# A change to a kernel

A Trainium2 kernel in raw Bass. Each change is traced through the code before it is run; then its result is given, and at the end why.

## The inputs

From the reference program:

~~~python
D_MODEL = 1024
BATCH = 1
SEQ = 512
DEPTH = 1
MIX_WIDTH = D_MODEL
MOBA_HEADS = 4
MOBA_WIDTH = MIX_WIDTH // 4
MOBA_DH = MOBA_WIDTH // MOBA_HEADS
MOBA_BLOCK = 256
MOBA_TOPK = 3
MOBA_Q_CHUNK = 16
MLSTM_HEADS = 4
MLSTM_WIDTH = MIX_WIDTH // 2
MLSTM_DV = MLSTM_WIDTH // MLSTM_HEADS
MLSTM_DQK = MLSTM_DV // 2
MLSTM_CHUNK = 64
MLSTM_CONV = 4
NSA_HEADS = 4
NSA_WIDTH = MIX_WIDTH - MOBA_WIDTH - MLSTM_WIDTH
NSA_DH = NSA_WIDTH // NSA_HEADS
NSA_CMP_LEN = 32
NSA_CMP_STRIDE = 16
NSA_CMP_HIDDEN = 256
NSA_SEL_BLOCK = 64
NSA_TOPN = 8
NSA_WINDOW = 512
NSA_Q_CHUNK = 64
D_FF = 4 * D_MODEL
NORM_EPS = 1e-6
NEG_INF = -1e30
IN_SPLITS = (
    MOBA_WIDTH, MOBA_WIDTH, MOBA_WIDTH,
    MLSTM_HEADS * MLSTM_DQK, MLSTM_HEADS * MLSTM_DQK,
    MLSTM_WIDTH, MLSTM_WIDTH,
    MLSTM_HEADS, MLSTM_HEADS,
    NSA_WIDTH,
    NSA_DH, NSA_DH, NSA_DH, NSA_DH, NSA_DH, NSA_DH,
    3 * NSA_HEADS,
)
D_IN = sum(IN_SPLITS)
kernel_name = 'hybrid_moba_mlstm_nsa_trunk'
def setup_inputs(seed: int = 0) -> dict:
    key = jax.random.key(seed)
    ks = jax.random.split(key, 14)
    f32 = jnp.float32
    def normal(k, shape, scale):
        return jax.random.normal(k, shape, f32) * scale
    qk_width = 2 * MLSTM_HEADS * MLSTM_DQK
    i_bias = normal(ks[5], (DEPTH, MLSTM_HEADS), 0.1)
    f_bias = jnp.linspace(3.0, 6.0, MLSTM_HEADS, dtype=f32)[None, :] + normal(ks[6], (DEPTH, MLSTM_HEADS), 0.1)
    return {
        'x': normal(ks[0], (BATCH, SEQ, D_MODEL), 1.0),
        'norm_g': 1.0 + normal(ks[1], (DEPTH, 4, D_MODEL), 0.02),
        'w_in': normal(ks[2], (DEPTH, D_MODEL, D_IN), D_MODEL ** -0.5),
        'mlstm_conv_w': normal(ks[3], (DEPTH, MLSTM_CONV, qk_width), MLSTM_CONV ** -0.5),
        'mlstm_conv_b': normal(ks[4], (DEPTH, qk_width), 0.02),
        'mlstm_gate_b': jnp.stack([i_bias, f_bias], axis=1),
        'nsa_cmp_pe': normal(ks[7], (DEPTH, 2, NSA_CMP_LEN, NSA_DH), 0.02),
        'nsa_cmp_w1': normal(ks[8], (DEPTH, 2, NSA_CMP_LEN * NSA_DH, NSA_CMP_HIDDEN), (NSA_CMP_LEN * NSA_DH) ** -0.5),
        'nsa_cmp_w2': normal(ks[9], (DEPTH, 2, NSA_CMP_HIDDEN, NSA_DH), NSA_CMP_HIDDEN ** -0.5),
        'head_g': 1.0 + normal(ks[10], (DEPTH, MIX_WIDTH), 0.02),
        'w_out': normal(ks[11], (DEPTH, MIX_WIDTH, D_MODEL), MIX_WIDTH ** -0.5),
        'w_mlp1': normal(ks[12], (DEPTH, D_MODEL, D_FF), D_MODEL ** -0.5),
        'w_mlp2': normal(ks[13], (DEPTH, D_FF, D_MODEL), D_FF ** -0.5),
    }
def setup_inputs(seed=0):
    import zlib
    import numpy as np
    out = dict(_drawn_inputs(seed))
    spreads = {}
    factors = {'mlstm_conv_b': 7.032, 'nsa_cmp_pe': 5.116, 'head_g': 3.844}
    for name, (base, spread) in spreads.items():
        noise = np.random.default_rng([zlib.crc32(name.encode()), seed]).standard_normal(out[name].shape)
        drawn = base * np.exp(spread * noise) if base else spread * noise
        out[name] = jnp.asarray(drawn.astype(out[name].dtype))
    for name, factor in factors.items():
        out[name] = (out[name] * factor).astype(out[name].dtype)
    return out
~~~

## The kernel

This version passes the check below. Parts that the changes do not touch are left out, as marked.

~~~python
from contextlib import ExitStack
import concourse.bass as bass
from concourse import mybir
ALU = mybir.AluOpType
ACT = mybir.ActivationFunctionType
AX = mybir.AxisListType
F32 = mybir.dt.float32
F32R = mybir.dt.float32r
BF16 = mybir.dt.bfloat16
I32 = mybir.dt.int32
P = 128
SEQ = 512
D = 1024
NT = SEQ // P
NC = D // P
DH = 64
DV = 128
HEADS = 4
# ... lines 19 to 23 left out
NP_ = NCMP + 1
# ... lines 25 to 29 left out
C_B, C_LQ, C_LK, C_LO, C_KVS, C_NQ, C_LV, C_MQ, C_MK, C_CMP, C_WO, C_MLP = 0, 2, 3, 4, 6, 7, 8, 10, 11, 12, 16, 20
FB = 4
NB = FF // P // FB
J_B, J_CONV, J_LO, J_LI, J_LF, J_KV, J_KS, J_NQ, J_GC, J_LV, J_MQ, J_MK, J_MB, J_H = (
# ... lines 34 to 45 left out
ML_UNITS = [(p, i) for p in range(2) for i in range(NT)]
ML_BANK = [2, 0]
S_BANK = [2, 3, 0, 1, 7]
O_BANK = [6, 6, 6, 6, 6, 7]
# ... lines 50 to 93 left out
def build(nc, x, norm_g, w_in, conv_w, conv_b, gate_b, cmp_pe, cmp_w1, cmp_w2, head_g, w_out, w1, w2, out):
    ctx = ExitStack()
    with ctx:
        base = (nc.sbuf_base + 63) // 64 * 64
        cursor = [base]
        def at(name, shape, dt, offset):
            return nc.alloc_sbuf_tensor_at(name, shape, dt, offset=offset)
        def put(name, shape, dt):
            size = 2 if dt == BF16 else 4
            for d in shape[1:]:
                size *= d
            size = (size + 63) // 64 * 64
            cursor[0] += size
            return at(name, shape, dt, cursor[0] - size)
# ... lines 108 to 115 left out
        nq_st = at("nq_st", [P, HEADS, SEQ], F32R, o_xt + 20480)
# ... lines 117 to 122 left out
        stat = put("stat", [P, 256], F32)
# ... lines 124 to 127 left out
        vis = put("vis", [P, NT], F32)
        rows = put("rows", [28, P], F32)
        cols = put("cols", [P, 28], F32)
        pe_rows = put("pe_rows", [CMP_LEN, P], F32)
        gb = put("gb", [HEADS, 2], F32)
        w2k = put("w2k", [P, 2, 2, DH], F32)
        w2v = put("w2v", [P, 2, DH], F32)
        peT = put("peT", [P, CMP_LEN], F32)
        junkb = put("junkb", [P, DV], F32)
        wide = put("wide", [P, 48], F32)
        fold = put("fold", [P, NP_], F32)
# ... lines 139 to 144 stand in the diff
        o_cg = cursor[0]
        cg = put("cg", [P, 4, 2, 2 * NP_], F32)
        hsb = at("hsb", [P, 2, CMP_HID], F32, o_cg)
        sel = at("sel", [HEADS, HEADS, P], F32R, o_cg)
        o_a = cursor[0]
        lv1 = at("lv1", [P, NT, HEADS, DV + 1], F32, o_a)
# ... lines 151 to 154 left out
        o_m = o_a + 32896
        mqT = at("mqT", [P, 2, SEQ], F32, o_m)
        mkT = at("mkT", [P, 2, SEQ], F32, o_m + 4096)
        nqT = at("nqT", [P, 2, SEQ], F32, o_m + 8192)
        gain_b = at("gain_b", [P, D], F32, o_m + 8192)
        mq_lo, mk_lo = at("mq_lo", [P, 2, SEQ], F32R, o_m), at("mk_lo", [P, 2, SEQ], F32R, o_m + 4096)
        nk_lo = at("nk_lo", [P, 2, SEQ], F32R, o_m + 12288)
# ... lines 162 to 170 stand in the diff
        oT = at("oT", [P, SEQ], F32, o_p + 6144)
        blk = at("blk", [P, CMP_LEN, NP_], F32, o_p + 8192)
        raw += [at("raw2", [P, CHUNK], F32, o_p), at("raw3", [P, CHUNK], F32, o_m + 22848)]
        work = at("work", [P, SEQ], F32, o_p + 8192)
        ysq = at("ysq", [P, SEQ], F32, o_p + 10240)
        junk = at("junk", [P, D], F32, o_p + 8192)
        o_r = o_p + 12288
        g_row = at("g_row", [HEADS, 3, SEQ], F32, o_r)
        m_split = at("m_split", [HEADS, 2, SEQ], F32R, o_r)
        nq_lo = at("nq_lo", [P, 2, SEQ], F32R, o_r)
        mk_st = [at("mk_st0", [P, 2, SEQ], F32R, o_m + 8192), at("mk_st1", [P, 2, SEQ], F32R, o_r)]
# ... lines 182 to 199 left out
        ps = ctx.enter_context(nc.psum_tensor("ps", [P, 8, 512], F32))
        SS_X, SS_ML, SS_NSA, SS_MB, SS_O, SS_X1, SS_Y = 0, 4, 20, 36, 52, 56, 60
        R_X, R_ML, R_NSA, R_MB, R_O, R_X1, R_Y = 68, 72, 88, 104, 120, 124, 128
        NMAX, RSUM, WK, ROOT = 132, 180, 228, 244
        BASE = 4
        def half_rows(m):
            return slice(DH * m, DH * m + DH)
# ... lines 207 to 222 left out
        nq_hi, nq_lo_ready, nk_hi, nk_lo_ready = (sem(n) for n in ("nq_hi", "nq_lo_ready", "nk_hi", "nk_lo_ready"))
# ... lines 224 to 237 left out
        job_done = sem("job_done")
        read_v, read_a = sem("read_v"), sem("read_a")
# ... lines 240 to 247 left out
        w_exp, w_ready = sem("w_exp"), sem("w_ready")
# ... lines 249 to 252 left out
        ml_s, ml_p, ml_o, ml_used, ml_ss = sem("ml_s"), sem("ml_p"), sem("ml_o"), sem("ml_used"), sem("ml_ss")
        ml_rn, nsa_rn, ml_y, nsa_y, moba_y = (sem(n) for n in ("ml_rn", "nsa_rn", "ml_y", "nsa_y", "moba_y"))
# ... lines 255 to 268 left out
        def reads(n):
            return (read_v if READER[n] == "v" else read_a), READER[:n + 1].count(READER[n])
# ... lines 271 to 344 left out
        def _(sp):
            def load_chunk(c):
# ... lines 347 to 350 left out
                elif C_WO <= c < C_WO + RAW:
                    sp.wait_ge(cmp_used, c - C_WO + 1)
# ... lines 353 to 372 left out
            sp.dma_start(gain_a[:], norm_g[0, 0:1, :].to_broadcast([P, D])).then_inc(gain0_in, 16)
# ... lines 374 to 386 left out
                sp.dma_start(w2k[:, :, s, :], cmp_w2[0, 0].rearrange("(t p) d -> p t d", p=P)).then_inc(small_in, 16)
            sp.dma_start(w2v[:], cmp_w2[0, 1].rearrange("(t p) d -> p t d", p=P)).then_inc(small_in, 16)
            for c in CHUNK_ORDER[3:]:
# ... lines 390 to 395 stand in the diff
                        sp.dma_start(nq_st[half_rows(1 - m), h, :].bitcast(F32), nq_lo[half_rows(m), p, :].bitcast(F32)).then_inc(nq_in, 16)
                load_chunk(c)
            def load_up(q):
# ... lines 399 to 416 left out
            for kind, h in MB_ORDER:
                p, m = divmod(h, 2)
                if kind == "k":
                    sp.wait_ge(mk_hi, h + 1)
                    sp.dma_start(mk_st[p][half_rows(1 - m), m, :].bitcast(F32),
                                 mk_st[p][half_rows(m), m, :].bitcast(F32)).then_inc(mk_in[p], 16)
                    if m == 1:
                        sp.wait_ge(mk_lo_ready, 2 * p + 2)
                        for e in range(2):
                            sp.dma_start(mk_low(p, e)[half_rows(1 - e), :].bitcast(F32),
                                         mk_low(p, e)[half_rows(e), :].bitcast(F32)).then_inc(ml_in[p], 16)
                else:
                    sp.wait_ge(mq_lo_ready, h + 1)
                    sp.dma_start(mq_st[half_rows(1 - m), h, :].bitcast(F32),
                                 mq_lo[half_rows(m), p, :].bitcast(F32)).then_inc(mq_in[p], 16)
            load_up(0)
            sp.wait_ge(s_done, 2 * NU)
            sp.dma_start(gain_b[:], norm_g[0, 2:3, :].to_broadcast([P, D])).then_inc(gain2_in, 16)
# ... lines 435 to 444 left out
            sp.dma_start(gain_a[:], norm_g[0, 3:4, :].to_broadcast([P, D])).then_inc(gain3_in, 16)
# ... lines 446 to 454 left out
        def _(pool):
# ... lines 456 to 478 left out
            def low_half(c):
                pool.wait_ge(hi_done, split_no(c) + 1)
                n, r = size(c), ring_slot(c)
                n0 = n // 2 if c in SHARED else 0
                nc.gpsimd.tensor_tensor(ring_l[r][:, n0:n], raw[c % RAW][:, n0:n], ring_h[r][:, n0:n].bitcast(F32),
                                        ALU.subtract).then_inc(lo_done, 1)
# ... lines 485 to 490 stand in the diff
                                                   fill=0.0, base=0, pattern=[[1, P]], channel_multiplier=-1)
                last.then_inc(w_ready, 1)
            low_half(C_WO)
            low_half(C_WO + 1)
            def moba_low(n):
                kind, h = MB_ORDER[n]
                p, m = divmod(h, 2)
                r = half_rows(m)
                if kind == "k":
# ... lines 500 to 503 left out
                    nc.gpsimd.tensor_tensor(mk_low(p, m)[r, :], mkT[r, p, :], mk_st[p][r, m, :].bitcast(F32), ALU.subtract
                                            ).then_inc(mk_lo_ready, 1)
                    pool.wait_ge(mk_lo_ready, h + 1)
                else:
                    pool.wait_ge(mq_hi, h + 1)
                    nc.gpsimd.tensor_tensor(mq_lo[r, p, :], mqT[r, p, :], mq_st[r, h, :].bitcast(F32), ALU.subtract
                                            ).then_inc(mq_lo_ready, 1)
                    pool.wait_ge(mq_lo_ready, h + 1)
            pool.wait_ge(lo_done, split_no(C_WO) + 2)
            for n in range(2):
# ... lines 514 to 523 stand in the diff
            low_half(C_WO + 2)
            low_half(C_WO + 3)
            pool.wait_ge(nsa_rn, 1)
            rn = stat[:, R_NSA:R_NSA + 16].rearrange("p (t h o) -> p t h o", h=HEADS, o=1).to_broadcast([P, NT, HEADS, DH])
            yn = y[:, :, 768:1024].rearrange("p t (h d) -> p t h d", h=HEADS)
            nc.gpsimd.tensor_tensor(yn, yn, rn, ALU.mult).then_inc(nsa_y, 1)
            for n in POOL_SLOTS:
# ... lines 531 to 535 left out
                nc.gpsimd.tensor_tensor(slot(ring_l, n), slot_source(n), slot(ring_h, n).bitcast(F32),
                                        ALU.subtract).then_inc(lo_done, 1)
            pool.wait_ge(gain3_in, 16)
            for t in range(NT):
                pool.wait_ge(acc_ready, PER_STRASSEN * LAST + 2 * t + 1)
                nc.gpsimd.tensor_tensor(yg[:, t, :], y[:, t, 0:512], gain_a[:, 0:512], ALU.mult).then_inc(yg_ready, 1)
        @block.scalar
        def _(act):
            def high_half(c):
                act.wait_ge(raw_in[c % RAW], raw_full(c))
                if c == C_WO + 3:
                    act.wait_ge(ml_o, len(ML_UNITS))
# ... lines 548 to 550 left out
                nc.scalar.activation(ring_h[r][:, 0:n], raw[c % RAW][:, 0:n], ACT.Copy).then_inc(hi_done, 1)
# ... lines 552 to 556 left out
            def x_root(t):
                act.wait_ge(x_in[t], 16)
                nc.scalar.activation(junk[:], xres[:, t, :], ACT.Square,
                                     accum_out=stat[:, SS_X + t:SS_X + t + 1]).then_inc(x_sq, 1)
                act.wait_ge(x_sq, t + 1)
                root(SS_X + t, ROOT + t)
            def x_high(t):
                act.wait_ge(xt_done, t + 1)
                for b in range(2):
                    nc.scalar.activation(xT_h[:, 4 * b:4 * b + 4, t * P:(t + 1) * P],
                                         ps[:, 2 * t + b, :].rearrange("p (c q) -> p c q", c=4),
                                         ACT.Copy).then_inc(xh_ready, 1)
# ... lines 569 to 580 left out
            def conv_linear(n):
                act.wait_ge(job_done, J_CONV + n + 1)
# ... lines 583 to 600 left out
            for t in range(NT):
                act.wait_ge(job_done, J_LO + t + 1)
                nc.scalar.activation(y[:, t, 256:768], ps[:, (J_LO + t) % 8, :], ACT.Sigmoid).then_inc(read_a, 1)
            high_half(7)
            act.wait_ge(job_done, J_LF + 1)
# ... lines 606 to 610 left out
            act.wait_ge(job_done, J_KV + 1)
            act.wait_ge(params_ready, 2)
            nc.scalar.activation(blk[:, :, NCMP], peT[:], ACT.Copy).then_inc(blk_ready, 1)
            for a in range(2):
                src = ps[:, J_KV % 8, :].rearrange("p (n b) -> p b n", b=16)[:, :, a:a + NCMP]
                last = nc.scalar.activation(blk[:, 16 * a:16 * a + 16, 0:NCMP], src, ACT.Copy)
                last.then_inc(read_a if a else blk_ready, 1)
            act.wait_ge(job_done, J_KS + 1)
            nc.scalar.activation(kselT[0:DH, :], ps[0:DH, J_KS % 8, :], ACT.Copy).then_inc(ks_ready, 1)
            nc.scalar.activation(kwinT[DH:P, :], ps[DH:P, J_KS % 8, :], ACT.Copy).then_inc(read_a, 1)
            act.wait_ge(ks_ready, 1)
            act.dma_start(kselT[DH:P, :], kselT[0:DH, :]).then_inc(dup_in, 16)
            act.wait_ge(read_a, reads(J_KS)[1])
# ... lines 624 to 626 left out
            for p in range(2):
                act.wait_ge(job_done, J_NQ + p + 1)
                nc.scalar.activation(nqT[:, p, :], ps[:, (J_NQ + p) % 8, :], ACT.Copy, scale=DH ** -0.5).then_inc(read_a, 1)
            act.wait_ge(job_done, J_GC + 1)
            nc.scalar.activation(gcol[:].rearrange("p t h -> p (t h)"), ps[:, J_GC % 8, 0:16], ACT.Copy).then_inc(gcol_ready, 1)
            nc.scalar.activation(emc[:].rearrange("p t h -> p (t h)"), ps[:, J_GC % 8, 16:32], ACT.Exp,
                                 scale=-1.0).then_inc(read_a, 1)
            high_half(10)
            high_half(11)
            for p in range(2):
                act.wait_ge(job_done, J_MQ + p + 1)
                nc.scalar.activation(mqT[:, p, :], ps[:, (J_MQ + p) % 8, :], ACT.Copy, scale=DH ** -0.5).then_inc(read_a, 1)
            act.wait_ge(job_done, J_MK + 2)
# ... lines 640 to 652 stand in the diff
                                                ps[:, (J_MB + h) % 8, j * P:SEQ].rearrange("p (i t) -> p i t", t=P),
                                                ACT.Exp, scale=-1.0, bias=gcol[:, j, h:h + 1])
# ... lines 655 to 660 stand in the diff
                for m in range(2):
                    h = 2 * p + m
# ... lines 663 to 669 stand in the diff
                p, m = divmod(h, 2)
                r = half_rows(m)
                if kind == "k":
                    if h == 0:
                        act.wait_ge(cs_done, 1)
                        act.wait_ge(read_v, reads(J_MK + 1)[1])
                    if h == 2:
                        act.wait_ge(co_done, 2)
                    nc.scalar.activation(mk_st[p][r, m, :], mkT[r, p, :], ACT.Copy).then_inc(mk_hi, 1)
                else:
                    if h == 0:
                        act.wait_ge(ml_y, 2)
# ... lines 682 to 687 stand in the diff
                if u == 3:
                    act.wait_ge(kv_cmp, 1)
                    nc.scalar.activation(kcT[:], ps[:, 4, 0:NP_], ACT.Copy).then_inc(kc_ready, 1)
                if u in (3, 4):
                    high_half(C_WO + u - 3)
# ... lines 693 to 699 left out
            def exp(s):
# ... lines 701 to 704 left out
                nc.scalar.activation(probs[:, s % 3, 0:w], ps[:, S_BANK[s % 5], 0:w], ACT.Exp,
                                     bias=stat[:, NMAX + s:NMAX + s + 1],
                                     accum_out=stat[:, RSUM + s:RSUM + s + 1]).then_inc(p_ready, 1)
            def copy_t(u):
# ... lines 709 to 712 left out
                nc.scalar.activation(block_of(pT[:, g % 2], 1, i, slice(0, i + 1)),
                                     ps[:, 5, 0:(i + 1) * P].rearrange("p (j q) -> p j q", q=P), ACT.Copy).then_inc(pt_a, 1)
            def copy_o(g):
# ... lines 716 to 718 left out
                nc.scalar.activation(oT[:], ps[:, O_BANK[g], :], ACT.Copy).then_inc(ot_ready, 1)
            def squares(g):
# ... lines 721 to 727 left out
                nc.scalar.activation(ysq[:].rearrange("p (i d) -> p i d", i=NT), y[:, :, y0:y0 + P],
                                     ACT.Square).then_inc(y_sq_ready, 1)
            def y_high(k):
                c = K_ORDER[k]
                act.wait_ge(yt_done, k + 1)
# ... lines 733 to 738 stand in the diff
                g, i = divmod(u, NT)
                if u + 1 < NU:
                    exp(2 * u + 2)
# ... lines 742 to 746 left out
                if u == 0:
                    act.wait_ge(ct_done, 1)
                    nc.scalar.activation(cexpT[:].rearrange("p t q -> p (t q)"), ps[:, 6, :], ACT.Copy).then_inc(ct_ready, 1)
# ... lines 750 to 764 left out
            def hm_high(t):
                for b in range(2):
                    act.wait_ge(hmt_done, 2 * t + b + 1)
                    nc.scalar.activation(xT_h[:, 4 * b:4 * b + 4, t * P:(t + 1) * P],
                                         ps[:, WO_BANK[t] + b, :].rearrange("p (c q) -> p c q", c=4),
                                         ACT.Copy).then_inc(hmh_ready, 1)
            def slot_high(n):
                act.wait_ge(*slot_loaded(n))
                act.wait_ge(*slot_free(n))
                nc.scalar.activation(slot(ring_h, n), slot_source(n), ACT.Copy).then_inc(hi_done, 1)
            for t in range(NT):
                for half in range(2):
# ... lines 777 to 780 left out
                    nc.scalar.activation(junk_w[:, 512 * half:512 * half + 512], ps[:, WO_BANK[t] + half, :], ACT.Square,
                                         accum_out=stat[:, c:c + 1]).then_inc(o_sq, 1)
# ... lines 783 to 793 left out
                for half in range(2):
                    act.wait_ge(x1_ready, 2 * t + half + 1)
                    c = SS_O + 2 * t + half
                    nc.scalar.activation(junk_w[:, 512 * half:512 * half + 512], xres[:, t, 512 * half:512 * half + 512], ACT.Square,
                                         accum_out=stat[:, c:c + 1]).then_inc(x1_sq, 1)
# ... lines 799 to 804 left out
            def relu_squared(f):
# ... lines 806 to 813 left out
                nc.scalar.activation(tile, tile, ACT.Square).then_inc(sq_ready, 1)
            def a_high(q):
# ... lines 816 to 818 left out
                nc.scalar.activation(a_h[:, q % 2, 0:3], squares_of(q)[:, 1:4, :], ACT.Copy).then_inc(ah_ready, 1)
            def a_sum_high(q):
                nc.scalar.activation(a_h[:, q % 2, 3:7], a_sum[q % 2][:], ACT.Copy).then_inc(sh_ready, 1)
# ... lines 822 to 895 left out
        def _(dve):
            steps = [0]
            def link(ins):
                steps[0] += 1
                ins.then_inc(chain, 1)
                dve.wait_ge(chain, steps[0])
            def rsqrt(ss, r, n, width):
                v, a, yv = stat[:, WK:WK + n], stat[:, WK + 8:WK + 8 + n], stat[:, r:r + n]
                if n > 8:
                    v, a = wide[:, 0:n], wide[:, 16:16 + n]
                link(nc.vector.tensor_scalar(v, stat[:, ss:ss + n], 1.0 / width, EPS, ALU.mult, ALU.add))
                link(nc.vector.tensor_scalar(yv.bitcast(I32), v.bitcast(I32), -0.5, float(0x5f3759df), ALU.mult, ALU.add))
                link(nc.vector.tensor_scalar(v, v, -0.5, None, ALU.mult))
                for k in range(3):
                    if n == 1:
                        link(nc.vector.scalar_tensor_tensor(a, yv, v, yv, ALU.mult, ALU.mult))
                    else:
                        link(nc.vector.tensor_tensor(a, yv, yv, ALU.mult))
                        link(nc.vector.tensor_tensor(a, a, v, ALU.mult))
                    if k < 2:
                        link(nc.vector.scalar_tensor_tensor(yv, a, 1.5, yv, ALU.add, ALU.mult))
                return nc.vector.scalar_tensor_tensor(yv, a, 1.5, yv, ALU.add, ALU.mult)
# ... lines 918 to 926 left out
            def normalise(t):
# ... lines 928 to 930 left out
                nc.vector.scalar_tensor_tensor(y[:, t, :], xres[:, t, :], stat[:, R_X + t:R_X + t + 1], gain_a[:],
                                               ALU.mult, ALU.mult).then_inc(hn_ready, 1)
            def chunk_low(c):
# ... lines 934 to 936 left out
                nc.vector.tensor_tensor(ring_l[r][:, 0:n], raw[c % RAW][:, 0:n], ring_h[r][:, 0:n].bitcast(F32),
                                        ALU.subtract).then_inc(lo_first, 1)
            def x_low(t):
                for b in range(2):
                    dve.wait_ge(xh_ready, 2 * t + b + 1)
                    nc.vector.tensor_tensor(xT_l[:, 4 * b:4 * b + 4, t * P:(t + 1) * P],
                                            ps[:, 2 * t + b, :].rearrange("p (c q) -> p c q", c=4),
                                            xT_h[:, 4 * b:4 * b + 4, t * P:(t + 1) * P].bitcast(F32),
                                            ALU.subtract).then_inc(xl_ready, 1)
# ... lines 946 to 955 left out
            for t in range(NT):
                dve.wait_ge(job_done, J_B + t + 1)
# ... lines 958 to 961 left out
            def silu(n):
                dve.wait_ge(conv_sig, n + 1)
                nc.vector.scalar_tensor_tensor(qkT[:, n, :], qkT[:, n, :], 1.0 if n < 2 else DH ** -0.5,
                                               sig[:, n % 2, :], ALU.mult, ALU.mult).then_inc(silu_done, 1)
            for n in range(4):
# ... lines 967 to 975 left out
                dve.wait_ge(read_v, reads(J_CONV + n)[1])
                nc.vector.tensor_copy(stat[:, WK:WK + 1], stat[:, WK:WK + 1]).then_inc(conv_acc, 1)
# ... lines 978 to 985 left out
            dve.wait_ge(job_done, J_LI + 1)
            nc.vector.scalar_tensor_tensor(g_row[:, 1, :], ps[0:HEADS, J_LI % 8, :], gb[:, 0:1], g_row[:, 0, :],
                                           ALU.add, ALU.subtract).then_inc(read_v, 1)
            dve.wait_ge(read_v, reads(J_LI)[1])
# ... lines 990 to 994 left out
            dve.wait_ge(job_done, J_GC + 1)
            nc.vector.tensor_copy(m_split[:, 0, :], g_row[:, 2, :]).then_inc(m_ready, 1)
            dve.wait_ge(m_ready, 1)
            nc.vector.tensor_tensor(m_split[:, 1, :], g_row[:, 2, :], m_split[:, 0, :].bitcast(F32), ALU.subtract).then_inc(m_ready, 1)
            for t in range(NT):
                dve.wait_ge(job_done, J_LV + t + 1)
                nc.vector.tensor_copy(lv1[:, t, :, 0:DV], ps[:, (J_LV + t) % 8, :].rearrange("p (h d) -> p h d", h=HEADS)
                                      ).then_inc(read_v, 1)
            for p in range(2):
                dve.wait_ge(job_done, J_MK + p + 1)
                nc.vector.tensor_copy(mkT[:, p, :], ps[:, (J_MK + p) % 8, :]).then_inc(read_v, 1)
# ... lines 1006 to 1017 stand in the diff
            last.then_inc(read_v, 1)
            dve.wait_ge(job_done, J_H + 2)
            nc.vector.tensor_copy(cg[:, 0], ps[:, HT_BANK, 0:4 * NP_].rearrange("p (t n) -> p t n", t=2)).then_inc(read_v, 1)
            def gelu():
                dve.wait_ge(read_v, READER.count("v"))
                hv = cg[:, 0].rearrange("p t (j n) -> p (t j) n", n=NP_)
                xv = cg[:, 1].rearrange("p t (j n) -> p (t j) n", n=NP_)
                link(nc.vector.tensor_tensor(xv, hv, hv[:, :, NCMP:NP_].to_broadcast([P, 4, NP_]), ALU.add))
                link(nc.vector.tensor_tensor(cg[:, 2], cg[:, 1], cg[:, 1], ALU.mult))
                link(nc.vector.tensor_scalar(cg[:, 2], cg[:, 2], 0.044715, 1.0, ALU.mult, ALU.add))
                nc.vector.tensor_tensor(cg[:, 2], cg[:, 2], cg[:, 1], ALU.mult).then_inc(gelu_arg, 1)
# ... lines 1029 to 1047 left out
            def cmp_max():
# ... lines 1049 to 1053 left out
                for m in range(2):
                    last = nc.vector.tensor_tensor(
                        cexp[:, :, 2 * m:2 * m + 2, :],
                        ps[:, 4 + m, 0:8 * NP_].rearrange("p (i a n) -> p i a n", i=NT, n=NP_),
                        wide[:, 32 + 8 * m:40 + 8 * m].rearrange("p (i a o) -> p i a o", i=NT, o=1).to_broadcast([P, NT, 2, NP_]),
                        ALU.subtract)
# ... lines 1060 to 1062 left out
            def cmp_probs():
                dve.wait_ge(cs_exp, 1)
                link(nc.vector.tensor_reduce(wide[:, 32:48], cexp[:].rearrange("p i a n -> p (i a) n"), AX.X, ALU.add))
                link(nc.vector.reciprocal(wide[:, 32:48], wide[:, 32:48]))
                rs = wide[:, 32:48].rearrange("p (i a) -> p i a", i=NT)
                link(nc.vector.tensor_tensor(rs, rs, vis[:].rearrange("p (i o) -> p i o", o=1).to_broadcast([P, NT, 4]), ALU.mult))
# ... lines 1069 to 1088 stand in the diff
                nc.vector.tensor_reduce(stat[:, NMAX + s:NMAX + s + 1], ps[:, S_BANK[s % 5], 0:w], AX.X, ALU.max,
                                        negate=True).then_inc(mx_done, 1)
            for u, (p, i) in enumerate(ML_UNITS):
                w = (i + 1) * P
                for m in range(2):
                    s, h = 2 * u + m, 2 * p + m
                    dve.wait_ge(ml_s, u + 1)
                    dve.wait_ge(w_ready, h + 1)
                    if s >= 3:
                        dve.wait_ge(ml_o, (s - 3) // 2 + 1)
                    nc.vector.tensor_tensor(probsT[:, s % 3, 0:w].rearrange("p (j t) -> p j t", t=P),
                                            ps[:, ML_BANK[u % 2] + m, 0:w].rearrange("p (j t) -> p j t", t=P),
# ... lines 1101 to 1120 stand in the diff
                if half == 0:
                    dve.wait_ge(gates_ready, 1)
                for i in (2 * half, 2 * half + 1):
                    last = nc.vector.tensor_tensor(
                        y[:, i, 768:1024].rearrange("p (h d) -> p h d", h=HEADS),
                        ps[:, 6, 256 * (i % 2):256 * (i % 2) + 256].rearrange("p (h d) -> p h d", h=HEADS),
                        gt[:, i, :].rearrange("p (h b) -> p h b", b=3)[:, :, 0:1].to_broadcast([P, HEADS, DH]), ALU.mult)
                last.then_inc(co_used, 1)
            def copy_t(u):
                g, i = divmod(u, NT)
# ... lines 1131 to 1146 left out
            def attn_out(g):
                br, p = PAIRS[g]
                dve.wait_ge(bt_done, g + 1)
                ob = ps[:, O_BANK[g], :].rearrange("p (a d) -> p a d", d=DH)
# ... lines 1151 to 1153 left out
                if br == "moba":
                    nc.vector.tensor_tensor(yv.rearrange("p i (m d) -> p i m d", m=2),
                                            ob.rearrange("p (i m) d -> p i m d", m=2),
                                            rv.rearrange("p (i m) d -> p i m d", m=2), ALU.mult).then_inc(bt_used, 1)
# ... lines 1158 to 1169 left out
            def y_low(k):
                c = K_ORDER[k]
                dve.wait_ge(yh_ready, k + 1)
                nc.vector.scalar_tensor_tensor(xT_l[:, c, :], ps[:, YT_BANK[k], :], cols[:, 20 + c:21 + c],
                                               xT_h[:, c, :].bitcast(F32), ALU.mult, ALU.subtract).then_inc(yl_ready, 1)
            for u in range(NU):
# ... lines 1176 to 1184 left out
                    attn_out(g - 1)
                if g and i == 1:
                    coefficients(g - 1)
# ... lines 1188 to 1195 stand in the diff
                    rsqrt(SS_NSA, R_NSA, 16, DH).then_inc(nsa_rn, 1)
                    dve.wait_ge(nsa_rn, 1)
            last_pair = len(PAIRS) - 1
# ... lines 1199 to 1209 left out
            nc.vector.tensor_tensor(ym, ym, stat[:, R_MB:R_MB + 16].rearrange("p (t h o) -> p t h o", h=HEADS, o=1)
                                    .to_broadcast([P, NT, HEADS, DH]), ALU.mult).then_inc(moba_y, 1)
            for k in range(4, 8):
                y_low(k)
            def hm_low(t):
                for b in range(2):
                    dve.wait_ge(hmh_ready, 2 * t + b + 1)
                    nc.vector.tensor_tensor(xT_l[:, 4 * b:4 * b + 4, t * P:(t + 1) * P],
                                            ps[:, WO_BANK[t] + b, :].rearrange("p (c q) -> p c q", c=4),
                                            xT_h[:, 4 * b:4 * b + 4, t * P:(t + 1) * P].bitcast(F32),
                                            ALU.subtract).then_inc(hml_ready, 1)
            def base(ss, n):
                c = BASE + 2 * n
                link(nc.vector.tensor_scalar(stat[:, c:c + 1], stat[:, ss:ss + 1], 1.0 / D, EPS, ALU.mult, ALU.add))
                nc.vector.tensor_scalar(stat[:, c + 1:c + 2], stat[:, c:c + 1], -0.5, None, ALU.mult).then_inc(base_ready, 1)
            for t in range(NT):
# ... lines 1226 to 1239 left out
                for half in range(2):
                    h = slice(512 * half, 512 * half + 512)
                    nc.vector.scalar_tensor_tensor(xres[:, t, h], ow[:, t % 2, h], stat[:, R_O + t:R_O + t + 1], xres[:, t, h],
                                                   ALU.mult, ALU.add).then_inc(x1_ready, 1)
                if t == NT - 2:
                    dve.wait_ge(hi_done, SLOT0 + 1)
                    nc.vector.tensor_tensor(slot(ring_l, 0), slot_source(0), slot(ring_h, 0).bitcast(F32),
                                            ALU.subtract).then_inc(lo_first, 1)
# ... lines 1248 to 1253 left out
                for half in range(2):
                    h = slice(512 * half, 512 * half + 512)
                    nc.vector.scalar_tensor_tensor(ow[:, t % 2, h], xres[:, t, h], stat[:, R_X1 + t:R_X1 + t + 1], gain_b[:, h],
                                                   ALU.mult, ALU.mult).then_inc(hm_ready, 1)
# ... lines 1258 to 1260 left out
            def finish(t):
# ... lines 1262 to 1267 left out
                nc.vector.tensor_tensor(gained[:, t % 2, :], y[:, t, 512:1024], gain_a[:, 512:1024], ALU.mult).then_inc(yg_ready, 1)
# ... lines 1269 to 1277 left out
            def a_sums(q):
# ... lines 1279 to 1284 left out
                nc.vector.tensor_tensor(s4, a12, s2, ALU.subtract).then_inc(s_ready, 1)
            def a_low(q):
# ... lines 1287 to 1290 left out
                nc.vector.tensor_tensor(a_l[:, q % 2, 3:7], a_sum[q % 2][:], a_h[:, q % 2, 3:7].bitcast(F32),
                                        ALU.subtract).then_inc(al_ready, 1)
# ... lines 1293 to 1380 left out
        def _(pe):
# ... lines 1382 to 1466 left out
            for h in range(HEADS):
# ... lines 1468 to 1471 left out
                nc.tensor.matmul(ps[:, (J_MB + h) % 8, :], sel[:, h, :], m_split[:, 1, :], start=False, stop=True).then_inc(job_done, 1)
            pe.wait_ge(*reads(J_MQ))
            pe.wait_ge(*reads(J_MQ + 1))
            pe.wait_ge(blk_ready, 2)
            pe.wait_ge(*reads(J_KV))
            for q in range(4):
# ... lines 1478 to 1487 left out
                last.then_inc(job_done if q == 3 else cmp_used, 1)
# ... lines 1489 to 1498 left out
            def ml_values(u):
                p, i = ML_UNITS[u]
                pe.wait_ge(ml_p, 2 * u + 2)
                if u == 1:
                    pe.wait_ge(*reads(J_MB + HEADS - 1))
                if u >= 2:
                    pe.wait_ge(ml_used, u - 1)
# ... lines 1506 to 1510 left out
                last.then_inc(ml_o, 1)
# ... lines 1512 to 1535 left out
            pe.wait_ge(*reads(J_MK + 1))
            pe.wait_ge(*reads(J_MB))
            ml_scores(0)
            pe.wait_ge(*reads(J_MB + 1))
            pe.wait_ge(read_v, reads(J_H)[1])
# ... lines 1541 to 1546 left out
            last.then_inc(job_done, 1)
            for u in range(len(ML_UNITS)):
# ... lines 1549 to 1561 left out
                if u == 4:
# ... lines 1563 to 1567 left out
                    for i in range(NT):
                        for p in range(2):
                            for m in range(2):
                                r = slice(DH * m, DH * m + DH)
                                c = (2 * i + p) * NP_
                                last = nc.tensor.matmul(ps[:, 4 + m, c:c + NP_], nqT[r, p, i * P:(i + 1) * P], kcT[r, :],
# ... lines 1574 to 1579 left out
                    score(0)
                    score(1)
                if u == 7:
                    score(2)
# ... lines 1584 to 1589 stand in the diff
            def cmp_out(half):
                pe.wait_ge(ct_ready, 1)
                if half:
                    pe.wait_ge(co_used, 1)
# ... lines 1594 to 1597 left out
            def transposes(s):
                u, m = divmod(s, 2)
# ... lines 1600 to 1625 left out
            def y_transposes(k):
                c = K_ORDER[k]
                for t in range(NT):
# ... lines 1629 to 1635 stand in the diff
                    s = 2 * u + m
                    if s + 4 < 2 * NU:
                        score(s + 4)
                    if m == 0 and g and i == 3:
# ... lines 1640 to 1647 left out
                    if u == NU - 2 and m == 1:
                        pe.wait_ge(ml_y, 2)
# ... lines 1650 to 1680 left out
            pe.wait_ge(lo_done, split_no(C_WO) + 4)
# ... lines 1682 to 1782 left out
~~~

## The check

Each version is built for the chip and then run in the instruction-level simulator with its race detector on. The run must end, and the outputs must be finite and agree with the reference within bounds. A version can fail by a data race, a semaphore race, a deadlock, NaN or inf, wrong values, a read of memory that it has not written, or a refusal by the build. The simulator fills memory that was never written with NaN and refuses most reads of bytes that still belong to an earlier tile. The race detector takes semaphore waits and drains, with what follows from them, as order. Queue order serves between TensorE's matmuls and transposes, except in the row-tile case below; on another engine it does not order a compute instruction's write after an earlier compute instruction's read, whatever the distance. It also counts as data races, when nothing orders them, two engines on one PSUM bank and 32-partition quadrant, reads included; two matmuls from different row tiles of one tiling mode into one bank and quadrant; and two Pool instructions in which different Q7 cores both read or both write the same 16 partitions, the cores being counted from each operand's start partition. A wait on an engine's compute instruction covers its earlier compute instructions. Most reads of SBUF or PSUM bytes last written under another tensor's name are refused, padding included.

## Change 1, to the kernel above

~~~diff
--- before.py
+++ after.py
@@ -139,6 +139,7 @@
         gt = put("gt", [P, NT, 12], F32)
         gcol = put("gcol", [P, NT, HEADS], F32)
         emc = put("emc", [P, NT, HEADS], F32)
+        den = put("den", [P, NT * HEADS], F32)
         kcT = put("kcT", [P, NP_], F32)
         gel = put("gel", [P, 2, 2 * NP_], F32)
         gelr = put("gelr", [P, 2, HEADS, NP_], F32)
@@ -162,9 +163,9 @@
         kselT = at("kselT", [P, SEQ], F32, o_m + 12288)
         kwinT = at("kwinT", [P, SEQ], F32, o_m + 14336)
         zB = at("zB", [P, NT, BN], F32, o_m + 16384)
-        hid = at("hid", [P, NT, HEADS, DV], F32, o_m + 22848)
+        hid = at("hid", [P, NT, HEADS, DV + 1], F32, o_m + 22848)
         mq_st = at("mq_st", [P, HEADS, SEQ], F32R, o_m + 22848)
-        o_p = o_m + 31040
+        o_p = o_m + 31104
         probs = at("probs", [P, 3, SEQ], F32, o_p)
         probsT = at("probsT", [P, 3, SEQ], F32, o_p + 6144)
         sig = at("sig", [P, 2, SEQ], F32, o_p)
@@ -390,6 +391,7 @@
                 if c == C_WO:
                     sp.wait_ge(hn_ready, NT)
                     sp.dma_start(gain_a[:], norm_g[0, 1:2, :].to_broadcast([P, D])).then_inc(gain1_in, 16)
+                if c == C_WO + 2:
                     for h in range(HEADS):
                         p, m = divmod(h, 2)
                         sp.wait_ge(nq_lo_ready, h + 1)
@@ -485,6 +487,13 @@
             for c in range(C_CMP):
                 low_half(c)
             for h in range(HEADS):
+                if h == 2:
+                    pool.wait_ge(job_done, J_MB + HEADS)
+                    for n in range(HEADS):
+                        r = half_rows(n % 2)
+                        pool.wait_ge(nq_hi, n + 1)
+                        nc.gpsimd.tensor_tensor(nq_lo[r, n // 2, :], nqT[r, n // 2, :], nq_st[r, n, :].bitcast(F32),
+                                                ALU.subtract).then_inc(nq_lo_ready, 1)
                 pool.wait_ge(w_exp, h + 1)
                 for i in range(NT):
                     last = nc.gpsimd.affine_select(out=block_of(W[:, h // 2], h % 2, i, i), in_=block_of(W[:, h // 2], h % 2, i, i), compare_op=ALU.is_ge,
@@ -514,10 +523,11 @@
                 moba_low(n)
             pool.wait_ge(ml_rn, 1)
             rn = stat[:, R_ML:R_ML + 16].rearrange("p (t h o) -> p t h o", h=HEADS, o=1).to_broadcast([P, NT, HEADS, DV])
-            nc.gpsimd.tensor_tensor(hid[:], hid[:], rn, ALU.mult).then_inc(ml_y, 1)
+            hv = hid[:, :, :, 0:DV]
+            nc.gpsimd.tensor_tensor(hv, hv, rn, ALU.mult).then_inc(ml_y, 1)
             pool.wait_ge(ml_y, 1)
             yml = y[:, :, 256:768].rearrange("p t (h d) -> p t h d", h=HEADS)
-            nc.gpsimd.tensor_tensor(yml, yml, hid[:], ALU.mult).then_inc(ml_y, 1)
+            nc.gpsimd.tensor_tensor(yml, yml, hv, ALU.mult).then_inc(ml_y, 1)
             pool.wait_ge(ml_y, 2)
             for n in range(2, 2 * HEADS):
                 moba_low(n)
@@ -640,13 +650,12 @@
             act.wait_ge(dup_in, 32)
             for k, keys_ in enumerate((kselT, kwinT)):
                 nc.scalar.activation(nk_st[:, k, :], keys_[:], ACT.Copy).then_inc(nk_hi, 1)
-            for h in range(HEADS):
-                p, m = divmod(h, 2)
-                if h == 0:
-                    act.wait_ge(read_a, reads(J_NQ + 1)[1])
-                nc.scalar.activation(nq_st[half_rows(m), h, :], nqT[half_rows(m), p, :], ACT.Copy).then_inc(nq_hi, 1)
             act.wait_ge(gcol_ready, 1)
             for h in range(HEADS):
+                if h == 2:
+                    act.wait_ge(read_a, reads(J_NQ + 1)[1])
+                    for n in range(HEADS):
+                        nc.scalar.activation(nq_st[half_rows(n % 2), n, :], nqT[half_rows(n % 2), n // 2, :], ACT.Copy).then_inc(nq_hi, 1)
                 act.wait_ge(job_done, J_MB + h + 1)
                 for j in range(NT):
                     last = nc.scalar.activation(block_of(W[:, h // 2], h % 2, slice(j, NT), j),
@@ -655,6 +664,12 @@
                 last.then_inc(read_a, 1)
                 act.wait_ge(read_a, reads(J_MB + h)[1])
                 nc.scalar.activation(zero1[:], zero1[:], ACT.Copy).then_inc(w_exp, 1)
+            def ml_evict(u):
+                p, i = ML_UNITS[u]
+                act.wait_ge(ml_o, u + 1)
+                nc.scalar.activation(hid[:, i, 2 * p:2 * p + 2, :],
+                                     ps[:, 7 - u % 2, :].rearrange("p (m d) -> p m d", m=2)[:, :, 0:DV + 1],
+                                     ACT.Copy).then_inc(ml_used, 1)
             def ml_squares(u):
                 p, i = ML_UNITS[u]
                 act.wait_ge(ml_used, u + 1)
@@ -663,7 +678,7 @@
                     c = SS_ML + HEADS * i + h
                     if 2 * u + m:
                         act.wait_ge(ml_ss, 2 * u + m)
-                    nc.scalar.activation(junkb[:, 0:DV], hid[:, i, h, :], ACT.Square,
+                    nc.scalar.activation(junkb[:, 0:DV], hid[:, i, h, 0:DV], ACT.Square,
                                          accum_out=stat[:, c:c + 1]).then_inc(ml_ss, 1)
             def moba_high(n):
                 kind, h = MB_ORDER[n]
@@ -682,6 +697,8 @@
                         act.wait_ge(read_a, reads(J_MQ + 1)[1])
                     nc.scalar.activation(mq_st[r, h, :], mqT[r, p, :], ACT.Copy).then_inc(mq_hi, 1)
             for u in range(len(ML_UNITS)):
+                if u >= 1:
+                    ml_evict(u - 1)
                 if u == 1:
                     act.wait_ge(gelu_arg, 1)
                     nc.scalar.activation(cg[:, 3], cg[:, 2], ACT.Exp, scale=-1.5957691216057308).then_inc(gelu_exp, 1)
@@ -733,6 +750,7 @@
                 nc.scalar.activation(xT_h[:, c, :], ps[:, YT_BANK[k], :], ACT.Copy,
                                      scale=cols[:, 20 + c:21 + c]).then_inc(yh_ready, 1)
             exp(0)
+            ml_evict(len(ML_UNITS) - 1)
             exp(1)
             ml_squares(len(ML_UNITS) - 1)
             for u in range(NU):
@@ -1006,12 +1024,6 @@
             for k, keys_ in enumerate((kselT, kwinT)):
                 dve.wait_ge(nk_hi, k + 1)
                 nc.vector.tensor_tensor(nk_lo[:, k, :], keys_[:], nk_st[:, k, :].bitcast(F32), ALU.subtract).then_inc(nk_lo_ready, 1)
-            dve.wait_ge(job_done, J_MB + HEADS)
-            for h in range(HEADS):
-                p, m = divmod(h, 2)
-                r = half_rows(m)
-                dve.wait_ge(nq_hi, h + 1)
-                nc.vector.tensor_tensor(nq_lo[r, p, :], nqT[r, p, :], nq_st[r, h, :].bitcast(F32), ALU.subtract).then_inc(nq_lo_ready, 1)
             dve.wait_ge(job_done, J_H + 1)
             for j in range(2):
                 last = nc.vector.tensor_copy(hsb[:, j, :], ps[:, CMP_BANK[j], 0:CMP_HID])
@@ -1069,20 +1081,18 @@
                 cv = cexp[:].rearrange("p i a n -> p (i a) n")
                 nc.vector.tensor_tensor(cv, cv, wide[:, 32:48].rearrange("p (a o) -> p a o", o=1).to_broadcast([P, 16, NP_]),
                                         ALU.mult).then_inc(cs_ready, 1)
-            def ml_out(u):
-                p, i = ML_UNITS[u]
-                dve.wait_ge(ml_o, u + 1)
-                if u:
-                    dve.wait_ge(ml_used, u)
-                ob = ps[:, 7 - u % 2, :].rearrange("p (m d) -> p m d", m=2)
-                d = stat[:, WK:WK + 2].rearrange("p (m o) -> p m o", o=1)
-                den = ob[:, :, DV:DV + 1]
-                link(nc.vector.scalar_tensor_tensor(d, den, -1.0, emc[:, i, 2 * p:2 * p + 2].rearrange("p (m o) -> p m o", o=1),
-                                                    ALU.mult, ALU.max))
-                link(nc.vector.tensor_tensor(d, den, d, ALU.max))
-                link(nc.vector.reciprocal(d, d))
-                nc.vector.tensor_tensor(hid[:, i, 2 * p:2 * p + 2, :], ob[:, :, 0:DV], d.to_broadcast([P, 2, DV]),
-                                        ALU.mult).then_inc(ml_used, 1)
+            def ml_norm():
+                dve.wait_ge(ml_used, len(ML_UNITS))
+                dve.wait_ge(ml_ss, 16)
+                d = hid[:].rearrange("p t h d -> p (t h) d")[:, :, DV]
+                ss, rn = stat[:, SS_ML:SS_ML + 16], stat[:, R_ML:R_ML + 16]
+                link(nc.vector.scalar_tensor_tensor(den[:], d, -1.0, emc[:].rearrange("p t h -> p (t h)"), ALU.mult, ALU.max))
+                link(nc.vector.tensor_tensor(den[:], den[:], d, ALU.max))
+                link(nc.vector.reciprocal(den[:], den[:]))
+                link(nc.vector.tensor_tensor(ss, ss, den[:], ALU.mult))
+                link(nc.vector.tensor_tensor(ss, ss, den[:], ALU.mult))
+                link(rsqrt(SS_ML, R_ML, 16, DV))
+                return nc.vector.tensor_tensor(rn, rn, den[:], ALU.mult)
             def row_max(s):
                 w = (s // 2 % NT + 1) * P
                 dve.wait_ge(s_done, s + 1)
@@ -1101,20 +1111,15 @@
                                             block_of(W[:, h // 2], h % 2, i, slice(0, i + 1)), ALU.mult).then_inc(ml_p, 1)
                 if u == 2:
                     gelu_rest()
-                if u >= 1:
-                    ml_out(u - 1)
                 if u == 1:
                     gelu()
                 if u == 3:
                     cmp_values()
                 if u == 5:
                     cmp_max()
-                if u == 6:
-                    cmp_probs()
             row_max(0)
             row_max(1)
-            ml_out(len(ML_UNITS) - 1)
-            dve.wait_ge(ml_used, len(ML_UNITS))
+            cmp_probs()
             row_max(2)
             def cmp_gated(half):
                 dve.wait_ge(co_done, half + 1)
@@ -1188,8 +1193,7 @@
                 if g >= 2 and i == 1:
                     head_sums(g - 2)
                 if u == 3:
-                    dve.wait_ge(ml_ss, 16)
-                    rsqrt(SS_ML, R_ML, 16, DV).then_inc(ml_rn, 1)
+                    ml_norm().then_inc(ml_rn, 1)
                     dve.wait_ge(ml_rn, 1)
                 if g == N_NSA + 1 and i == 2:
                     dve.wait_ge(y_ss, 2)
@@ -1584,6 +1588,7 @@
                     score(3)
             def cmp_transposes():
                 pe.wait_ge(cs_ready, 1)
+                pe.wait_ge(ml_used, len(ML_UNITS))
                 for i in range(NT):
                     last = nc.tensor.transpose(ps[:, 6, i * P:(i + 1) * P], cexp[:, i].rearrange("p a n -> p (a n)"), ident[:])
                 last.then_inc(ct_done, 1)
@@ -1629,7 +1634,7 @@
                     last = nc.tensor.transpose(ps[:, YT_BANK[k], t * P:(t + 1) * P], y[:, t, c * P:(c + 1) * P], ident[:])
                 last.then_inc(yt_done, 1)
             pe.wait_ge(cs_sub, 1)
-            pe.wait_ge(ml_used, len(ML_UNITS))
+            pe.wait_ge(ml_used, len(ML_UNITS) - 1)
             for u in range(NU):
                 g, i = divmod(u, NT)
                 for m in range(2):
~~~

### Trace

1. Hunks in order.
- `den` [P,16] is added, 64 bytes per partition.
- `hid` grows to DV+1 columns; `o_p` moves to `o_m + 31104`.
- SP: the `nq_st` DMAs move from chunk `C_WO` (16) to `C_WO + 2` (18).
- Pool: the `nq_lo` subtracts arrive from DVE at h == 2; semaphores `job_done`, `nq_hi`, `nq_lo_ready`.
- Pool: the `ml_y` multiplies use `hv = hid[..., 0:DV]`.
- ACT: the `nq_st` copies move to h == 2 of the `W` loop.
- ACT: new `ml_evict` copies banks 7/6 into `hid` and increments `ml_used`.
- ACT: `ml_squares` slices `0:DV`; `ml_evict(u - 1)` is called in the loop, `ml_evict(7)` after `exp(0)`.
- DVE: the `nq_lo` block and `ml_out` go; `ml_norm` is new; `cmp_probs` moves after `row_max(1)`.
- PE: `cmp_transposes` waits `ml_used` ≥ 8; the wait before the attention loop drops to 7.

2. Sizes. `hid` is 4·4·129·4 = 8256 bytes, and 22848 + 8256 = 31104, matching the new `o_p`. `mq_st` (8192 bytes) still fits under it. Growth is 128 bytes; no sum needed.

3. Arithmetic. Old: hid = o·d with d = 1/max(den, −den, emc), then rsqrt(Σhid²/DV + EPS). New: ss = Σo², multiplied twice by d, rn = rsqrt(..)·d, Pool forms o·rn. Equal. Index `SS_ML + HEADS*i + h` matches the `(t h)` order of `den` and `emc`. `d` has step 129 and all operands start at partition 0 in SBUF; legal on DVE. Each op but the last is chained by `link`, including `link(rsqrt(...))`, so `chain` counts stay whole. `den` is first written by `ml_norm`'s first op.

4. `ml_used` counts. ACT gives 1..7 in trips u = 1..7, and 8 after `exp(0)`. PE `ml_values(u)` waits `ml_used ≥ u − 1`: u = 2 (bank 7) needs 1, the eviction of unit 0 from bank 7; u = 7 (bank 6) needs 6, unit 5. Right banks. A cycle? `ml_evict(u−1)` needs `ml_o ≥ u`, from `ml_values(u−1)`, which needs `ml_p ≥ 2u`; DVE issues these before `gelu()` or `cmp_values()` of that trip. At u = 1, `ml_evict(0)` stands before `wait_ge(gelu_arg, 1)` and does not need it. At u = 3, `ml_evict(2)` precedes the `kc_ready` copy; PE needs `kcT` only at its u = 4. No cycle in printed lines; the call position of `ml_squares` in the loop is left out.

5. Banks 6 and 7 after the loop. Unit 7 uses bank 7 − 1 = 6; `cmp_transposes` writes bank 6 and now waits 8. Unit 6 uses bank 7; `score(4)` writes `S_BANK[4]` = 7 after `ml_used ≥ 7`, which is unit 6's eviction. Both closed. `ml_evict(7)` needs only `ml_o ≥ 8` and `exp(0)`, which needs `row_max(0)`, ahead of `cmp_probs` on DVE. `ml_squares` and `ml_evict` share ACT, and `act.wait_ge(ml_used, u + 1)` orders the read of `hid`.

6. Bytes under `hid`. `raw3` sits at `o_m + 22848`, the same address. It holds chunk 15 (the list has `raw2`, `raw3`). Before the first `hid` write: PE's read of it in the compress matmuls. PE consumed the fourth compress chunk before `ml_values(0)`; so `ml_o ≥ 1` carries the order, as far as the printed `for q in range(4)` loop and PE queue order show. The extra 64 bytes formerly belonged to the head of `raw2`/`probs` and now belong to `hid`.

7. `nq_lo` on Pool. It aliases `g_row` and `m_split` at `o_r`; `pool.wait_ge(job_done, J_MB + HEADS)` covers the PE reads of `m_split`, which followed `m_ready`. Inputs: `nq_hi ≥ n + 1` orders `nq_st` and, through ACT's `read_a` wait, `nqT`. Cycle check: ACT at h == 2 needs only `reads(J_NQ + 1)`; SP's waits sit at chunk 18, later than before; Pool's `w_ready` 3 and 4 are delayed but depend on nothing after them.

8. Pool neighbours of the four subtracts. Between n and n + 1 the only line is `pool.wait_ge(nq_hi, n + 1)`, a wait on ACT. n = 0: partitions 0–63, free p = 0. n = 1: partitions 64–127, p = 0. n = 2: 0–63, p = 1. n = 3: 64–127, p = 1. The check counts cores from each operand's start partition. For n = 0, cores 0–3 take partitions 0–63; for n = 1, cores 0–3 take 64–127: disjoint partitions. n = 0 with n = 2: same cores on the same partitions. n = 1 with n = 3: likewise. Among the four there is no conflict.

9. Against the `affine_select` instructions. These run on `block_of(W[...])`, whose in and out span 128 partitions from 0, so partitions 64–127 go to cores 4–7. The subtracts n = 1 and n = 3 read and write partitions 64–127 with cores 0–3. Are they ordered? Before: the last select of h = 1 does `last.then_inc(w_ready, 1)`, and Pool never waits on `w_ready`. Pool's waits are `job_done ≥ J_MB + 4` and `nq_hi`. The J_MB matmuls precede the PE code that depends on `w_ready`, and ACT's copies depend on `read_a` and `job_done`; neither follows the h = 0, 1 selects. After: the h = 2 selects wait `w_exp ≥ 3`, from ACT, which does not wait on `nq_lo_ready`. So select(h=1) and subtract n = 1, and subtract n = 3 and select(h=2), are unordered Pool pairs in which different cores both read and both write partitions 64–79. The Trainium skill, "GPSIMD Engine Reference", warns that consecutive Pool instructions are no barrier between the Q7 cores.

10. Does the rule need the same bytes? Its wording names the same 16 partitions, not the same bytes, and `W` and `nq_lo` are different tensors. The printed code is built around the partition reading: `moba_low`, the only other half-partition Pool work, is preceded by `pool.wait_ge(lo_done, split_no(C_WO) + 2)`, a wait on Pool's own full-width `low_half`, and each of its ops ends with `pool.wait_ge(mq_lo_ready, h + 1)` or `mk_lo_ready`; `pool.wait_ge(ml_y, 2)` fences the later ones. The new block has no such self-wait at either end.

11. Remaining. `cmp_probs` and `rsqrt` use `wide[:, 32:48]` and `wide[:, 0:32]`, disjoint. The removed `dve.wait_ge(ml_used, 8)` guarded `stat[WK]` reuse, no longer written by `ml_out`. PE's waits on `nq_in` are left out.

12. Weighing. Arithmetic, counts and banks 6/7 close. The first fault met is the unfenced half-partition Pool subtract (n = 1) against the full-width selects; the missing order holds on every schedule. The doubt is whether the detector needs overlapping bytes. The forecast is a data race.

Verdict before the run: it fails with a data race (chance of passing: 20 in 100).

### Result

The version failed with a data race.

~~~text
RaceCondition: Serialization hazard (Pool instruction with Q7 core 4 reading SBUF partitions 64-79 then Pool instruction with Q7 core 0 reading SBUF partitions 64-79): the earlier instruction is Pool instruction #38 and engine Pool is only synchronized with Pool instructions through #30 when the current instruction issues; two Q7 cores both reading, or both writing, the same 16 SBUF partitions at the same time can corrupt data and hang the Pool engine (seen on trn2 hardware). Make the Pool engine wait for the earlier instruction's completion before it issues the current one.
Earlier instruction:
I-408 :  PL TensorScalarAffineSelect out=[dt.float32@W_59_set+2304:[[5120, 128], [1, 128]]] in=[R[Pool_zero], dt.float32@W_59_set+2304:[[5120, 128], [1, 128]]] base=0 pattern=[[1, 128]] channel_multiplier=-1 compare_op=AluOpType.is_ge fill_value=nan  update:S[w_ready]++1
Current instruction:
I-413 :  PL TensorTensor wait:S[nq_hi]>=2 out=[dt.float32r@nq_lo_122_set+65536:[[1024, 64], [1, 512]]] in=[dt.float32@nqT_100_set+65536:[[1024, 64], [1, 512]], dt.float32@nq_st_61_set+131584:[[2048, 64], [1, 512]]] op=AluOpType.subtract  update:S[nq_lo_ready]++1
~~~

## Trying a fix

Step 9 found this fault. Instruction #38 (I-408) is the select of h = 1 that increments `w_ready`; I-413, with `nq_hi` ≥ 2, is subtract n = 1. Pool is synchronized only through #30, so cores 4 and 0 both read partitions 64-79. The opposite edge also needs a wait.

~~~diff
--- before.py
+++ after.py
@@ -490,4 +490,5 @@
                 if h == 2:
                     pool.wait_ge(job_done, J_MB + HEADS)
+                    pool.wait_ge(w_ready, h)
                     for n in range(HEADS):
                         r = half_rows(n % 2)
@@ -495,4 +496,5 @@
                         nc.gpsimd.tensor_tensor(nq_lo[r, n // 2, :], nqT[r, n // 2, :], nq_st[r, n, :].bitcast(F32),
                                                 ALU.subtract).then_inc(nq_lo_ready, 1)
+                    pool.wait_ge(nq_lo_ready, HEADS)
                 pool.wait_ge(w_exp, h + 1)
                 for i in range(NT):
~~~

At h = 2 the selects have given `w_ready` exactly 2 increments, so the first wait covers #38 and everything before it. The four subtracts give `nq_lo_ready` 4, so the second orders them before the next select. Both waits need only earlier Pool work and add neither increments nor bytes. The remaining risk is a second fault hidden in left-out lines, such as the moved evictions or the moved `nq_st` DMAs. Chance of passing: 77 in 100.

The patched version passed the check.

The run confirms that the fault is gone and that no second one was hidden behind it; the patched version was not run on a chip. The patch cures the fault: it keeps the four subtracts on Pool and gives up only their overlap with the selects on either side. The `w_ready` and `nq_lo_ready` waits were run together, so neither is proven alone.

## Why change 1 failed

The rule comes from the check and the message: two Q7 cores may not both read, or both write, the same 16 partitions unordered, the cores being counted from each operand's start partition. The bytes need not overlap. Before the change the subtracts ran on DVE, and the Pool work printed beside these selects was full-width, so each core kept its own partitions.

The message reports corruption and hangs on trn2 hardware.

The trace in hindsight. Step 9 decided it, by finding that no Pool wait on `w_ready` is printed. The message settles the doubt of steps 10 and 12: shared partitions suffice, without shared bytes. Step 9's second pair, subtract n = 3 against the h = 2 selects, is fenced in the patched version by the `nq_lo_ready` wait; its failure alone is not run. Step 9 inferred the 128-partition span of `block_of`, whose definition is left out; I-408 confirms it. Steps 4, 6 and 11 rested in part on left-out lines.

To carry over. When work moves onto Pool, compare the start partitions of its operands with those of the Pool instructions before and after it. Where different Q7 cores would both read, or both write, the same 16 partitions, check that a wait orders the two instructions, directly or through another engine, even where the tensors differ.
